# A change to a kernel

A Trainium2 kernel in Tile. Each change is traced through the code before it is run; then its result is given, and at the end why.

## The inputs

From the reference program:

~~~python
D_MODEL = 1024
BATCH = 1
SEQ = 2048
DEPTH = 1
DEC_BATCH = 8
DEC_SEQ = 4
PAST_LEN = 16384
PAGE_SIZE = 128
D_MIX = D_MODEL
GLA_HEADS = 4
GLA_DV = (D_MIX // 2) // GLA_HEADS
GLA_DK = GLA_DV // 2
GLA_KW = GLA_HEADS * GLA_DK
GLA_VW = GLA_HEADS * GLA_DV
GLA_GATE_RANK = 16
GLA_GATE_TAU = 16.0
SSD_INNER = D_MIX - GLA_VW
SSD_HEAD_DIM = 64
SSD_HEADS = SSD_INNER // SSD_HEAD_DIM
SSD_GROUPS = 2
SSD_STATE = 128
SSD_CONV = 4
SSD_CONV_CH = SSD_INNER + 2 * SSD_GROUPS * SSD_STATE
CHUNK = 64
MEM_LEN = 256
XA_HEADS = 4
XA_HEAD_DIM = D_MODEL // XA_HEADS
D_FF = -(-8 * D_MODEL // (3 * 256)) * 256
IN_SIZES = (GLA_KW, GLA_KW, GLA_VW, GLA_VW, GLA_GATE_RANK, SSD_INNER, SSD_CONV_CH, SSD_HEADS)
IN_COLS = sum(IN_SIZES)
EPS = 1e-6
kernel_name = 'hymba_gla_ssd_xmem_step'
~~~

The reference program's inputs, by name, type and shape:

~~~text
x_prompt: float32 [1, 2048, 1024]
x_sample: float32 [8, 4, 1024]
mem_prompt: float32 [1, 256, 1024]
state_gla: float32 [1, 8, 4, 64, 128]
state_ssm: float32 [1, 8, 8, 64, 128]
state_conv: float32 [1, 8, 3, 1024]
cache_mem_k: float32 [1, 8, 256, 4, 256]
cache_mem_v: float32 [1, 8, 256, 4, 256]
ln_mix_pre: float32 [1, 1024]
ln_mix_post: float32 [1, 1024]
w_in: float32 [1, 1024, 3096]
gla_gate_w2: float32 [1, 16, 256]
gla_gate_b: float32 [1, 256]
gla_norm_w: float32 [1, 128]
ssd_conv_w: float32 [1, 4, 1024]
ssd_conv_b: float32 [1, 1024]
ssd_dt_bias: float32 [1, 8]
ssd_A_log: float32 [1, 8]
ssd_D: float32 [1, 8]
ssd_norm_w: float32 [1, 512]
w_out: float32 [1, 1024, 1024]
ln_xa_pre: float32 [1, 1024]
ln_xa_post: float32 [1, 1024]
mem_norm_w: float32 [1, 1024]
w_xq: float32 [1, 1024, 1024]
w_xk: float32 [1, 1024, 1024]
w_xv: float32 [1, 1024, 1024]
w_xo: float32 [1, 1024, 1024]
ln_ffn_pre: float32 [1, 1024]
ln_ffn_post: float32 [1, 1024]
w_gate: float32 [1, 1024, 2816]
w_up: float32 [1, 1024, 2816]
w_down: float32 [1, 2816, 1024]
~~~

## The kernel

This version passes the check below. Parts that the changes do not touch are left out, as marked.

~~~python
from collections import deque
from contextlib import ExitStack
import numpy as np
import concourse.bass as bass
import concourse.tile as tile
from concourse import mybir
from concourse._compat import with_exitstack
from concourse.masks import make_identity
F32 = mybir.dt.float32
F32R = mybir.dt.float32r
I32 = mybir.dt.int32
# ... lines 12 to 17 stand in the diff
BT = 512
CH = 128
NS = 32
NR = 8
FF = 2816
FT = FF // P
EPS = 1e-6
MEM = 256
AHEAD = 40
COLS = dict(gmix=KT, gxa=KT, gff=KT, gmem=KT, gate_b=2, glaw=1, convw=32, convb=8, dtb=8, alog=8, Dh=8, D=4, ssd_w=4)
def f(ap):
    return ap.bitcast(F32)
@with_exitstack
def hymba_kernel(ctx: ExitStack, tc: tile.TileContext, a: dict, o: dict, dbg: dict | None = None):
# ... lines 32 to 36 left out
    const = ctx.enter_context(tc.tile_pool(name="const", bufs=1))
    sctx = ctx.enter_context(ExitStack())
    samp = sctx.enter_context(tc.tile_pool(name="samp", bufs=1, side="right"))
    small = ctx.enter_context(tc.tile_pool(name="small", bufs=4))
    wctx = ctx.enter_context(ExitStack())
    wp = wctx.enter_context(tc.tile_pool(name="wp", bufs=2))
# ... lines 43 to 45 left out
    def mxt():
        return mx.tile([P, 512], F32, name="mx")
    def acct():
        return acc.tile([P, 512], F32, name="acc")
    side, back = deque(), deque()
    def step(q):
        while q:
            try:
                next(q[0])
                return
            except StopIteration:
                q.popleft()
    def drain(q):
        while q:
            step(q)
    NJ = seq // 256
    mixT = tc.dram_tile([NJ, P, 2048], F32, name="mixT")
    def cload(name, shape, src, eng=None):
# ... lines 64 to 66 left out
    ident = const.tile([P, P], F32, name="ident")
# ... lines 68 to 81 left out
    gmix, gxa, gff, gmem, gate_b, glaw, convb, dtb, alog, Dh, Dw, ssdw = (
        cv[n] for n in ("gmix", "gxa", "gff", "gmem", "gate_b", "glaw", "convb", "dtb", "alog", "Dh", "D", "ssd_w"))
    convw = cv["convw"].rearrange("p (i j) -> p i j", j=4)
    last = [None]
    def wload(src, pieces=1, pool=None, raws=None):
        raw = (raws or wp).tile([P, 1024], F32, name="wraw", bufs=2)
        nc.sync.dma_start(out=raw, in_=src)
        hi, lo = ((pool or wp).tile([P, 1024], F32R, name=n, bufs=1 if pool else 3) for n in ("whi", "wlo"))
        w = 1024 // pieces
        with tc.high_priority(offset=AHEAD):
# ... lines 92 to 96 left out
    def three(ps, wh, wl, ah, al, start, stop, more=False):
        nc.tensor.matmul(ps, lhsT=wh, rhs=ah, start=start, stop=False, skip_group_check=more)
        nc.tensor.matmul(ps, lhsT=wh, rhs=al, start=False, stop=False, skip_group_check=more)
        nc.tensor.matmul(ps, lhsT=wl, rhs=ah, start=False, stop=stop, skip_group_check=more)
    def rstd_of(ss, n, width, rows=P, cols=1):
        ms = small.tile([P, 8], F32, name="ms")
        nc.vector.tensor_scalar(ms[:rows, :cols], ss, 1.0 / width, EPS, op0=ALU.mult, op1=ALU.add)
        rs = small.tile([P, 8], F32, name=n)
        nc.gpsimd.tensor_tensor(out=rs[:rows, :cols], in0=ms[:rows, :cols], in1=nhalf[:rows, :cols], op=ALU.pow)
        return rs
# ... lines 107 to 117 left out
        nc.scalar.activation(e, e, AF.Exp, scale=-1.0)
# ... lines 119 to 131 left out
        for j, ps in enumerate(pss):
            nc.scalar.activation(t[:, j], ps[:, 0:w], AF.Abs, bias=gate_b[:, j:j + 1])
            nc.vector.tensor_scalar(out[:, j], ps[:, 0:w], gate_b[:, j:j + 1], 0.0, op0=ALU.add, op1=ALU.min)
        nc.scalar.activation(t, t, AF.Exp, scale=-1.0)
        nc.scalar.activation(t, t, AF.Ln, bias=1.0)
# ... lines 137 to 145 left out
    pa1 = lctx.enter_context(tc.tile_pool(name="pa1", bufs=1, reuse_waits="tile"))
    actx = ExitStack()
    def right_pool(name):
        return actx.enter_context(tc.tile_pool(name=name, bufs=1, side="right", reuse_waits="tile"))
# ... lines 150 to 157 left out
    nxt = deque()
# ... lines 159 to 166 left out
            sss = small.tile([P, 8], F32, name="ss")
# ... lines 168 to 176 left out
        ss = small.tile([P, 8], F32, name="ss")
# ... lines 178 to 191 left out
        rs = rstd_of(ss[:, 0:4], "rs", D, cols=4)
        if has_s:
            nc.vector.tensor_copy(rcol[:, 0:4], rs[:, 0:4])
        ps = mxt()
# ... lines 196 to 211 left out
        sx = None
        if has_s:
            sx = pa1.tile([P, 8, NS], F32, name="sx")
# ... lines 215 to 223 left out
        for kt in range(KT):
# ... lines 225 to 244 left out
    for _ in tokens(0):
# ... lines 246 to 276 left out
    def memory():
      with ExitStack() as mctx:
        pm = mctx.enter_context(tc.tile_pool(name="pm", bufs=1, side="right"))
# ... lines 280 to 284 left out
        def load(q):
            r = mt_([P, 2, MEM], "memr", bufs=2)
            nc.scalar.dma_start(out=r, in_=a["memT"][q * 2 * P:(q + 1) * 2 * P].rearrange("(k p) m -> p k m", p=P))
            raws.append(r)
        def parts(q):
            r = raws[q]
            for k in range(2):
                kt = 2 * q + k
                nc.scalar.activation(mh[:, kt], r[:, k], AF.Copy, scale=gmem[:, kt:kt + 1])
                nc.vector.scalar_tensor_tensor(ml[:, kt], r[:, k], gmem[:, kt:kt + 1], f(mh)[:, kt], op0=ALU.mult, op1=ALU.subtract)
# ... lines 295 to 297 left out
        order = mctx.enter_context(ExitStack())
        order.enter_context(tc.issue_after(last[0].ins))
        ss = mt_([P, 2], "mss")
# ... lines 301 to 310 left out
        rs = rstd_of(ss[:, 0:2], "rs", D, cols=2)
        ps = mxt()
# ... lines 313 to 391 left out
    def block(b):
# ... lines 393 to 395 left out
        xh, xl, sx = xst.pop(b)
# ... lines 397 to 402 left out
        def pieces(pss):
            if has_s:
                return [(pss[0][:, 0:272], 0, 272, False), (pss[1][:, 0:240], 272, 512, False), (pss[1][:, 240:272], 0, 32, True)]
            return [(pss[0], 0, 512, False)]
# ... lines 407 to 454 left out
        for pp, lo, hi, of_s in fm_narrow(12):
# ... lines 456 to 462 left out
        drain(side)
# ... lines 464 to 499 left out
        bb = pa.tile([P, 4, BT], F32, name="bd")
# ... lines 501 to 561 left out
        drain(side)
# ... lines 563 to 565 left out
        if has_s:
            side.append(s_turn(s_z, psv, pa.tile([P, 512], F32, name="xdt")[:NS]))
            drain(back)
# ... lines 569 to 578 left out
        def turned(first, c, y):
            ps = mxt()
            for j in range(4):
                nc.tensor.transpose(ps[:, j * P:(j + 1) * P], y[:, j * P:(j + 1) * P], ident)
            if c % 2 == 0:
                mts[first] = pa2.tile([P, 2, 4, CH], F32, name="mt", bufs=2)
            m = mts[first][:, c % 2]
            if first:
                for j in range(4):
                    nc.scalar.activation(m[:, j], ps[:, j * P:(j + 1) * P], AF.Copy, scale=ssdw[:, j:j + 1])
            else:
                nc.scalar.activation(m, ps.rearrange("p (j t) -> p j t", t=CH), AF.Copy, scale=glaw)
            if c % 2 == 1:
                nc.scalar.dma_start(out=mixT[b * (NCH // 2) + c // 2].rearrange("p (h k t) -> p h k t", h=2, t=CH)[:, :, first:first + 4], in_=mts[first])
# ... lines 593 to 650 left out
            ss = small.tile([P, 8], F32, name="ss")
# ... lines 652 to 674 left out
        pg, psv = tm(1)
# ... lines 676 to 712 left out
        drain(side)
        if b + 1 < NB:
            drain(nxt)
# ... lines 716 to 755 left out
            ss = small.tile([P, 8], F32, name="ss")
# ... lines 757 to 770 left out
    drain(back)
# ... lines 772 to 781 left out
    hX = tc.dram_tile([seq, D], F32, name="hX")
    hXs = tc.dram_tile([NS, D], F32, name="hXs")
    sm2 = {}
    def sample_mixer():
      mixS, rsel, rmk = (sm2[n] for n in ("mixS", "rsel", "rmk"))
      with ExitStack() as mctx:
        pm = mctx.enter_context(tc.tile_pool(name="sm", bufs=1, side="right", reuse_waits="tile"))
# ... lines 789 to 1002 left out
            ss = small.tile([P, 8], F32, name="ss")
# ... lines 1004 to 1031 left out
    def residual(parts, ss, rows, xs, of=None):
        st = small.tile([P, 8], F32, name="st", bufs=2)
        nc.vector.tensor_tensor(st[:rows, 0:1], ss[:rows, 0:1], ss[:rows, 1:2], op=ALU.add)
        rs = rstd_of(st[:rows, 0:1], "rs", D, rows=rows)
        for m, x, s in zip(parts, xs, of or parts):
            nc.vector.scalar_tensor_tensor(m[:rows], s[:rows], rs[:rows, 0:1], x[:rows], op0=ALU.mult, op1=ALU.add)
# ... lines 1038 to 1041 left out
    half = lambda t: [t[:, 0:512], t[:, 512:1024]]
# ... lines 1043 to 1062 left out
        ps = mxt()
        for kt in range(KT):
# ... lines 1065 to 1073 left out
    def samples():
        nonlocal ps_
        yield from sample_mixer()
        with tc.tile_pool(name="ps", bufs=1, side="right", reuse_waits="tile") as ps_:
            for st in (s_mix, s_query, s_attend, s_out):
                yield from st()
    def s_mix():
        m = ps_.tile([NS, D], F32, name="s_h")
        ss = small.tile([P, 8], F32, name="s_sq", bufs=1)
# ... lines 1083 to 1087 left out
        ss = small.tile([P, 8], F32, name="ss")
        nc.scalar.activation(hn, m, AF.Square, accum_out=ss[:NS, 0:1])
        rs = rstd_of(ss[:NS, 0:1], "rs", D, rows=NS)
# ... lines 1091 to 1101 left out
    def s_attend():
        q = sv["qT"]
        psc = mxt()
        for r in range(NR):
            qm = ps_.tile([P, KT, NS], F32, name="sqm", bufs=1)
            nc.vector.tensor_tensor(qm, q, sm2["rmk"][:, r].rearrange("p s t -> p (s t)").unsqueeze(1).broadcast_to([P, KT, NS]), op=ALU.mult)
            for kt in range(KT):
                hd = kt // 2
# ... lines 1110 to 1116 left out
        nm = small.tile([P, 8], F32, name="nm")
        sm = small.tile([P, 8], F32, name="sm")
# ... lines 1119 to 1124 left out
        ps = mxt()
        for mt in range(2):
            nc.tensor.transpose(ps[:, mt * P:(mt + 1) * P], p[:, mt * P:(mt + 1) * P], ident)
        pT = ps_.tile([P, 8, NS], F32, name="spT", bufs=1)
# ... lines 1129 to 1144 left out
        ps = mxt()
# ... lines 1146 to 1153 left out
        ss = small.tile([P, 8], F32, name="s_sq", bufs=1)
# ... lines 1155 to 1162 left out
    accA = ctx.enter_context(tc.tile_pool(name="accA", bufs=2, space=PSUM))
    accB = ctx.enter_context(tc.tile_pool(name="accB", bufs=1, space=PSUM))
    accC = ctx.enter_context(tc.tile_pool(name="accC", bufs=1, space=PSUM))
    pf, praw, pst = (ctx.enter_context(tc.tile_pool(name=n, bufs=1, reuse_waits="tile")) for n in ("pf", "praw", "pst"))
    rctx, xctx = (ctx.enter_context(ExitStack()) for _ in range(2))
# ... lines 1168 to 1174 stand in the diff
        for g in list(posts):
            try:
                next(g)
            except StopIteration:
                posts.remove(g)
    NU = FT // 2
    xp = tc.dram_tile([7, NJ, P, 512], F32, name="xp")
    xps = tc.dram_tile([7, P, 2 * NS], F32, name="xps")
    xq = tc.dram_tile([NJ, P, 2048], F32, name="xq")
    pT = tc.dram_tile([NJ, P, 2048], F32, name="pT")
    aT = tc.dram_tile([NJ, P, NU, 512], F32, name="aT")
    wT = tc.dram_tile([4, P, NU, 512], F32, name="wT")
    yp = tc.dram_tile([NJ, P, 2048], F32, name="yp")
    BLOCKS = [list(range(j, min(j + 3, NJ))) for j in range(0, NJ, 3)]
    PARTS = [(0, 2), (2, 3), (5, 3), (8, 3)]
    AT = {"C11": 0, "C12": 1, "C21": 2, "C22": 3}
# ... lines 1191 to 1196 stand in the diff
        nc.vector.tensor_tensor(b(t, 1), b(b2, 1), b(t, 0), op=ALU.subtract)
        yield
        nc.vector.tensor_tensor(b(b2, 0), b(b2, 1), b(b2, 0), op=ALU.subtract)
        nc.vector.tensor_tensor(b(b1, 1), b(b1, 1), b(t, 1), op=ALU.subtract)
    def pieces(w, b1, b2, t, dst):
        def put(i, t, at):
            nc.gpsimd.dma_start(out=dst(i), in_=t[:, at * w:(at + 1) * w])
        put(0, b1, 0)
        put(1, b1, 1)
        put(5, b2, 1)
        for _ in sums(w, b1, b2, t):
            put(3, t, 0)
            put(2, t, 1)
            yield
        put(4, b2, 0)
        put(6, b1, 1)
# ... lines 1213 to 1232 stand in the diff
    def weight_sums(src, dst, u):
        b1, b2, t = (stage() for _ in range(3))
        for n, b in enumerate((b1, b2)):
            nc.sync.dma_start(out=b, in_=src(n))
        yield
        yield
        for _ in sums(512, b1, b2, t):
            nc.gpsimd.dma_start(out=dst[0][:, u], in_=t[:, 0:512])
            nc.gpsimd.dma_start(out=dst[1][:, u], in_=t[:, 512:1024])
            yield
# ... lines 1243 to 1329 stand in the diff
        srcs = [wd(0, 0), wd(0, 1), ts(1), ts(0), ts(2), wd(1, 1), ts(3)]
        def part(i, k0, k1):
# ... lines 1332 to 1341 stand in the diff
        ws = NS // 2 if blk == len(BLOCKS) - 1 else 0
        w = n * P + ws
        by = lambda r: r[:, 0:4 * w].rearrange("p (k w) -> p k w", w=w)
        def part(i, n0, n1):
# ... lines 1346 to 1412 stand in the diff
    def rows(j, m):
        return slice((2 * j + m) * P, (2 * j + m + 1) * P)
    def add_rows(t, src):
        nc.gpsimd.dma_start(out=t, in_=src, accum_op=ALU.add)
    def rstd_rows(ss):
        st = small.tile([P, 8], F32, name="sq3", bufs=4)
        nc.vector.tensor_tensor(st[:, 0:1], ss[:, 0:1], ss[:, 1:2], op=ALU.add)
        return rstd_of(st[:, 0:1], "rs", D)
    def scaled(y, rs, ga):
        nc.vector.scalar_tensor_tensor(y, y, rs[:, 0:1], ga, op0=ALU.mult, op1=ALU.mult)
    def pause(n):
# ... lines 1424 to 1434 stand in the diff
            if name in KEEP or name == "C21":
                nc.scalar.copy(t, ps)
            else:
                nc.vector.tensor_tensor(t, ps, t, op=ALU.add)
# ... lines 1439 to 1513 stand in the diff
            if i not in sg:
                sg[i] = pg.tile([P, 384], F32, name="sg", bufs=5)
            t = sg[i][:, 0:w]
            if name in KEEP:
                nc.scalar.copy(t, ps[:, 0:w])
            elif name == "C21":
# ... lines 1520 to 1526 stand in the diff
        js = BLOCKS[blk]
        n = len(js)
        og = pg.tile([P, 1536], F32, name="og")[:, 0:n * 512].rearrange("p (j q c) -> p j q c", q=4, c=P)
        by = lambda x: x[:, 0:n * P].rearrange("p (j c) -> p j c", c=P)
        def ev(name, ps):
            if name in KEEP:
                t = t3[KEEP[name]] = pg.tile([P, 384], F32, name="t", bufs=3)
                nc.scalar.copy(t[:, 0:w], ps[:, 0:w])
                return
            i = AT[name]
            s = sg[i]
            t = ps
            if name != "C21":
                t = t3[name]
                nc.vector.tensor_tensor(t[:, 0:w], ps[:, 0:w], t[:, 0:w], op=ALU.add)
            nc.vector.tensor_tensor(og[:, :, i], by(t), by(s), op=ALU.mult)
            if w > n * P:
                nc.vector.tensor_tensor(s_f[:, 2 * u + i // 2, i % 2], t[:, n * P:w], s[:, n * P:w], op=ALU.mult)
# ... lines 1545 to 1594 stand in the diff
        ss = small.tile([P, 8], F32, name="s_sq", bufs=1)
        ws = deque()
        def load(i):
            if i < 2 * FT:
                n, kt = divmod(i, FT)
                w = pd.tile([P, 512], F32, name="w", bufs=3)
                nc.sync.dma_start(out=w, in_=a["w_down"][n, kt // 2, :, (kt % 2) * 512:(kt % 2 + 1) * 512])
                ws.append(w)
# ... lines 1603 to 1605 left out
        for n in range(2):
            ps = mxt()
            for kt in range(FT):
                load(n * FT + kt + 2)
                g0 = (kt % 4) * 32
                nc.tensor.matmul(ps[g0:g0 + 32], lhsT=s_f[:, kt].rearrange("p h t -> p (h t)"), rhs=ws.popleft(),
                                 start=kt < 4, stop=kt >= FT - 4, tile_position=(0, g0))
# ... lines 1613 to 1632 stand in the diff
            return res_g(i)
# ... lines 1634 to 1647 stand in the diff
        rate[:] = RATES[kind]
        if kind == "o":
            gain_row(px, "ln_mix_post")
            for u in range(4):
                aux.append(weight_sums(lambda n, u=u: flat2(wqk)[n, u], wX[1], u))
        if kind == "s":
            for u in range(4):
                aux.append(weight_sums(lambda n, u=u: flat2(wvo)[n, u], wX[2], u))
        if kind == "v":
            gain_row(px, "ln_xa_post")
        if kind == "g":
            if i == 0:
                pg = fctx.enter_context(tc.tile_pool(name="pg", bufs=1, reuse_waits="tile"))
            for u in range(NU):
# ... lines 1662 to 1673 stand in the diff
        samp2 = ctx.enter_context(tc.tile_pool(name="samp2", bufs=1, side="right", reuse_waits="tile"))
        sm2["mixS"] = samp2.tile([P, 8, NS], F32, name="mixS")
        sm2["rsel"] = samp2.tile([NS, NR], F32, name="rsel")
# ... lines 1677 to 1758 stand in the diff
def _tm(w):
    k, n = w.shape
    return np.ascontiguousarray(w.reshape(k // 256, 2, P, n // 512, 512).transpose(3, 0, 2, 1, 4)).reshape(n // 512, k // 256, P, 1024)
def _quads(w):
# ... lines 1763 to 1810 left out
def kernel(**inputs):
# ... lines 1812 to 1826 left out
    got = r.results[0]
    return tuple(np.ascontiguousarray(t) for t in unlay({n: got[f"out_{n}_dram"] for n in outs}, seq))
~~~

## The check

Each version is built for the chip and then run in the instruction-level simulator with its race detector on. The run must end, and the outputs must be finite and agree with the reference within bounds. A version can fail by a data race, a semaphore race, a deadlock, NaN or inf, wrong values, a read of memory that it has not written, or a refusal by the build. The simulator fills memory that was never written with NaN and refuses most reads of bytes that still belong to an earlier tile. Tile gives a tile its slot at its first write; tiles of one tag take their slots in the order in which the code first writes them, while other ready work may be reordered; a deadlock over slots is found when the kernel is built. The race detector takes semaphore waits and drains, with what follows from them, as order. Queue order serves between TensorE's matmuls and transposes, except in the row-tile case below; on another engine it does not order a compute instruction's write after an earlier compute instruction's read, whatever the distance. It also counts as data races, when nothing orders them, two engines on one PSUM bank and 32-partition quadrant, reads included; two matmuls from different row tiles of one tiling mode into one bank and quadrant; and two Pool instructions in which different Q7 cores both read or both write the same 16 partitions, the cores being counted from each operand's start partition. A wait on an engine's compute instruction covers its earlier compute instructions. Most reads of SBUF or PSUM bytes last written under another tensor's name are refused, padding included.

## Change 1, to the kernel above

~~~diff
--- before.py
+++ after.py
@@ -12,6 +12,7 @@
 AF = mybir.ActivationFunctionType
 ALU = mybir.AluOpType
 PSUM = bass.MemoryType.PSUM
+ENGINES = {getattr(mybir.EngineType, n) for n in ("PE", "DVE", "Activation", "Pool", "SP")}
 P = 128
 D = 1024
 KT = D // P
@@ -1168,7 +1169,6 @@
     rp = rctx.enter_context(tc.tile_pool(name="rx", bufs=1, reuse_waits="tile"))
     px = xctx.enter_context(tc.tile_pool(name="px", bufs=1, side="right", reuse_waits="tile"))
     RW = 2048
-    YB = 6
     pg = pd = samp2 = s_f = None
     posts = []
     def tick():
@@ -1191,6 +1191,21 @@
     KEEP = {"p0": "C11", "p2": "C12", "p3": "C22"}
     def stage():
         return pst.tile([P, 1024], F32, name="st", bufs=3)
+    chain, seen = {}, [None]
+    def pin(loose=False):
+        traced = nc.cur_bb.bb.instructions
+        k = len(traced)
+        new = []
+        while k and traced[k - 1] is not seen[0]:
+            k -= 1
+            new.append(traced[k])
+        for i in reversed(new):
+            if loose or i.engine not in ENGINES or not i.name.startswith("I-"):
+                continue
+            if i.engine in chain:
+                tc.add_manual_dep(i, chain[i.engine], mybir.DependencyInfo(mybir.DependencyClass.NoSync, mybir.DependencyReason.DATA), reason="order of issue")
+            chain[i.engine] = i.name
+        seen[0] = traced[len(traced) - 1]
     def sums(w, b1, b2, t):
         b = lambda t, i: t[:, i * w:(i + 1) * w]
         nc.vector.tensor_tensor(b(t, 0), b(b2, 0), b(b1, 0), op=ALU.subtract)
@@ -1213,20 +1228,25 @@
     def sample_chunk():
         cw = NS // 2
         w = 4 * cw
-        t = [stage() for _ in range(3)]
+        t = [samp2.tile([P, 2 * w], F32, name=f"sx{i}") for i in range(3)]
         for half in range(2):
-            h = pg.tile([P, D], F32, name="h")
+            h = pg.tile([P, D], F32, name="h", bufs=1)
             nc.sync.dma_start(out=h[:cw], in_=hXs[half * cw:(half + 1) * cw])
+            yield
+            yield
             ss = small.tile([P, 8], F32, name="ss")
             for n in range(2):
                 junk = mxt()
                 nc.scalar.activation(junk[:cw], h[:cw, n * 512:(n + 1) * 512], AF.Square, accum_out=ss[:cw, n:n + 1])
             nc.vector.tensor_tensor(ss[:cw, 2:3], ss[:cw, 0:1], ss[:cw, 1:2], op=ALU.add)
             rs = rstd_of(ss[:cw, 2:3], "rs", D, rows=cw)
+            yield
             nc.vector.tensor_scalar(h[:cw], h[:cw], rs[:cw, 0:1], None, op0=ALU.mult)
+            yield
             ps = mxt()
             for kt in range(KT):
                 nc.tensor.transpose(ps[:, kt * cw:(kt + 1) * cw], h[:cw, kt * P:(kt + 1) * P], ident[:cw, :cw])
+            yield
             nc.vector.tensor_tensor(t[half][:, 0:2 * w].rearrange("p (k t) -> p k t", t=cw), ps[:, 0:2 * w].rearrange("p (k t) -> p k t", t=cw),
                                     gff.unsqueeze(2).broadcast_to([P, KT, cw]), op=ALU.mult)
         yield from pieces(w, *t, lambda i: xps[i])
@@ -1243,87 +1263,93 @@
         nc.gpsimd.dma_start(out=dst[2][:, u], in_=b2[:, 0:512])
         nc.gpsimd.dma_start(out=dst[3][:, u], in_=b1[:, 512:1024])
         yield
-    def unit(got, src, n):
-        w = n * P
-        raw = praw.tile([P, 2048], F32, name="raw", bufs=2)
-        q = src(raw)
-        t = {}
-        def op(out, x, y, o):
-            t[out] = pf.tile([P, 512], F32, name="sum", bufs=2)[:, 0:w].rearrange("p (k c) -> p k c", c=P)
+    TURN = [0, 1, 3, 2, 5, 4, 6]
+    class Unit:
+        def __init__(self, src, n):
+            self.w = n * P
+            self.q = src(praw.tile([P, 2048], F32, name="raw", bufs=2))
+            self.t, self.got = {}, {}
+        def op(self, out, x, y, o):
+            t, q = self.t, self.q
+            t[out] = pf.tile([P, 512], F32, name="sum", bufs=2)[:, 0:self.w].rearrange("p (k c) -> p k c", c=P)
             x, y = (q[i] if isinstance(i, int) else t[i] for i in (x, y))
             nc.vector.tensor_tensor(t[out], x, y, op=o)
-        def parts(v):
+        def hi(self, i):
+            if i == 1:
+                self.op("S1", 2, 3, ALU.add)
+            if i == 3:
+                self.op("S2", "S1", 0, ALU.subtract)
+            if i == 2:
+                self.op("S4", 1, "S2", ALU.subtract)
+            if i == 5:
+                self.op("S3", 0, 2, ALU.subtract)
+            v = {0: self.q[0], 1: self.q[1], 6: self.q[3]}
+            v = v[i] if i in v else self.t[{3: "S1", 2: "S2", 5: "S4", 4: "S3"}[i]]
+            w = self.w
             s = pf.tile([P, 1024], F32R, name="s", bufs=4)
             hi, lo = s[:, 0:w], s[:, 512:512 + w]
             h3, l3 = (x.rearrange("p (k c) -> p k c", c=P) for x in (hi, lo))
             nc.scalar.activation(h3, v, AF.Copy)
-            nc.vector.tensor_tensor(l3, v, f(h3), op=ALU.subtract)
-            got.append((hi, lo))
-        yield
-        op("S1", 2, 3, ALU.add)
-        parts(q[0])
-        yield
-        op("S2", "S1", 0, ALU.subtract)
-        parts(q[1])
-        yield
-        parts(t["S2"])
-        yield
-        parts(t["S1"])
-        op("S4", 1, "S2", ALU.subtract)
-        yield
-        op("S3", 0, 2, ALU.subtract)
-        parts(t["S3"])
-        yield
-        parts(t["S4"])
-        yield
-        parts(q[3])
-        yield
-    def unit_x(got, src, j):
+            self.got[i] = hi, lo
+            return lambda: nc.vector.tensor_tensor(l3, v, f(h3), op=ALU.subtract)
+    def unit_x(src, j):
         def load(raw):
             nc.sync.dma_start(out=raw, in_=src[j])
             v = raw.rearrange("p (h u e t) -> p h u e t", h=2, e=2, t=P)
             return [v[:, i // 2, :, i % 2] for i in range(4)]
-        return unit(got, load, 4)
-    def unit_g(got, u, m):
+        return Unit(load, 4)
+    def unit_g(u, m):
         def load(raw):
             nc.sync.dma_start(out=raw, in_=a["w_gu"][m, u].rearrange("p q c -> p (q c)"))
             return [raw[:, i * 512:(i + 1) * 512].rearrange("p (k c) -> p k c", c=P) for i in range(4)]
-        return unit(got, load, 4)
-    def unit_d(got, p, j):
+        return Unit(load, 4)
+    def unit_d(p, j):
         u0, n = PARTS[p]
         def load(raw):
             r = raw[:, 0:n * 512]
             nc.sync.dma_start(out=r, in_=aT[j][:, u0:u0 + n].rearrange("p u c -> p (u c)"))
             v = r.rearrange("p (u e h t) -> p u e h t", e=2, h=2, t=P)
             return [v[:, :, i % 2, i // 2] for i in range(4)]
-        return unit(got, load, n)
-    res = [None] * 7
-    made = [0]
-    ring = [7, None]
-    def room():
-        k = made[0] % ring[0]
-        made[0] += 1
-        return (ring[1] if k == 7 else rp).tile([P, 2 * RW], F32R, name=f"r{k}")
-    def residents(loads):
-        flat = [(i, ld) for i in range(7) for ld in loads[i]]
-        q = deque()
-        def ld(k):
-            if k < len(flat):
-                q.append(flat[k][1](stage()))
-        for k in range(3):
-            ld(k)
-        yield
-        for k, (i, _) in enumerate(flat):
-            if k == 0 or flat[k - 1][0] != i:
-                r = room()
-                hi, lo = r[:, 0:RW], r[:, RW:2 * RW]
-            for v, at in q.popleft():
-                nc.scalar.activation(at(hi), v, AF.Copy)
-                nc.vector.tensor_tensor(at(lo), v, f(at(hi)), op=ALU.subtract)
-            ld(k + 3)
-            if k + 1 == len(flat) or flat[k + 1][0] != i:
-                res[i] = hi, lo
-                yield
+        return Unit(load, n)
+    made, ring = [0], [7, None]
+    inside, spent = {}, set()
+    class Pieces:
+        def __init__(self, k, loads):
+            self.k, self.at, self.full = k, {}, set()
+            self.flat = [(i, n + 1 == len(loads[i]), ld) for i in TURN for n, ld in enumerate(loads[i])]
+            self.n, self.lo, self.q = 0, None, deque()
+        def load(self):
+            n = self.n + len(self.q)
+            if n < len(self.flat):
+                self.q.append(self.flat[n][2](stage()))
+        def smaller(self):
+            if self.lo:
+                self.lo()
+                self.lo = None
+                i, end, _ = self.flat[self.n - 1]
+                if end:
+                    self.full.add(i)
+                self.load()
+        def done(self):
+            return self.n == len(self.flat) and not self.lo
+        def step(self):
+            self.smaller()
+            if self.n == len(self.flat):
+                return
+            i, _, _ = self.flat[self.n]
+            if i not in self.at:
+                k = made[0] % ring[0]
+                if k in inside and inside[k] not in spent:
+                    return
+                made[0] += 1
+                inside[k] = self.k, i
+                r = (ring[1] if k == 7 else rp).tile([P, 2 * RW], F32R, name=f"r{k}")
+                self.at[i] = r[:, 0:RW], r[:, RW:2 * RW]
+            v, at = self.q.popleft()
+            hi, l = (at(r) for r in self.at[i])
+            nc.scalar.activation(hi, v, AF.Copy)
+            self.lo = lambda: nc.vector.tensor_tensor(l, v, f(hi), op=ALU.subtract)
+            self.n += 1
     def res_w(w, t, u0, n):
         wd = lambda h, e: w[h, u0:u0 + n, :, e * 512:(e + 1) * 512].rearrange("u p c -> p u c")
         ts = lambda i: t[i][:, u0:u0 + n]
@@ -1332,10 +1358,10 @@
             def load(t):
                 v = t[:, 0:(k1 - k0) * 512]
                 nc.sync.dma_start(out=v.rearrange("p (k c) -> p k c", c=512), in_=srcs[i][:, k0:k1])
-                return [(v, lambda r: r[:, k0 * 512:k1 * 512])]
+                return v, lambda r: r[:, k0 * 512:k1 * 512]
             return load
         cuts = [(0, 2), (2, n)] if n > 2 else [(0, n)]
-        return residents([[part(i, *c) for c in cuts] for i in range(7)]), 512
+        return [[part(i, *c) for c in cuts] for i in range(7)], 512
     def res_g(blk):
         js = BLOCKS[blk]
         n = len(js)
@@ -1346,67 +1372,18 @@
             def load(t):
                 v = t[:, 0:(n1 - n0) * 512]
                 nc.sync.dma_start(out=v.rearrange("p (j c) -> p j c", c=512), in_=xp[i, js[n0]:js[n0] + n1 - n0].rearrange("j p c -> p j c"))
-                return [(v.rearrange("p (j k c) -> p k j c", k=4, c=P), lambda r: by(r)[:, :, n0 * P:n1 * P].rearrange("p k (j c) -> p k j c", c=P))]
+                return v.rearrange("p (j k c) -> p k j c", k=4, c=P), lambda r: by(r)[:, :, n0 * P:n1 * P].rearrange("p k (j c) -> p k j c", c=P)
             return load
         def sample_part(i):
             def load(t):
                 v = t[:, 0:4 * ws]
                 nc.sync.dma_start(out=v, in_=xps[i])
-                return [(v.rearrange("p (k c) -> p k c", c=ws), lambda r: by(r)[:, :, n * P:w])]
+                return v.rearrange("p (k c) -> p k c", c=ws), lambda r: by(r)[:, :, n * P:w]
             return load
         cuts = [(0, 2), (2, n)] if n > 2 else [(0, n)]
-        return residents([[part(i, *c) for c in cuts] + ([sample_part(i)] if ws else []) for i in range(7)]), w
-    tail = [None]
-    rate, due = [0, 0], [0, 0]
-    aux = deque()
-    def group(got, n, w, ev, nxt_):
-        def product(ps, i, start, rs):
-            (sh, sl), (rh, rl) = got[i], rs[i]
-            for k in range(n):
-                ks, c = slice(k * P, (k + 1) * P), slice(k * w, (k + 1) * w)
-                three(ps[:, 0:w], sh[:, ks], sl[:, ks], rh[:, c], rl[:, c], start and k == 0, k == n - 1, not start)
-        def after():
-            for q in nxt_:
-                step(q)
-            tick()
-            for i, q in enumerate((back, aux)):
-                due[i] += rate[i]
-                while due[i] >= 10:
-                    due[i] -= 10
-                    step(q)
-        A = accA.tile([P, 512], F32, name="accA")
-        product(A, 0, True, res)
-        ev("p0", A)
-        after()
-        if tail[0]:
-            tail[0]()
-        B = accB.tile([P, 512], F32, name="accB")
-        product(B, 1, True, res)
-        ev("C11", B)
-        after()
-        product(A, 2, False, res)
-        ev("p2", A)
-        after()
-        C = accC.tile([P, 512], F32, name="accC")
-        product(C, 3, True, res)
-        ev("p3", C)
-        after()
-        product(A, 4, False, res)
-        ev("C22", A)
-        after()
-        product(C, 5, False, res)
-        ev("C12", C)
-        after()
-        mine = list(res)
-        def last(between=None):
-            product(A, 6, False, mine)
-            if between:
-                between()
-            ev("C21", A)
-            after()
-            tail[0] = None
-        tail[0] = last
+        return [[part(i, *c) for c in cuts] + ([sample_part(i)] if ws else []) for i in range(7)], w
     gain = {}
+    later = []
     def gain_row(pool, src):
         gain[src] = pool.tile([P, D], F32, name="ga")
         nc.sync.dma_start(out=gain[src], in_=a[src].broadcast_to([P, D]))
@@ -1424,11 +1401,11 @@
         for _ in range(n):
             yield
     def quads(j, post, squares):
-        y, ss = {}, {}
+        y, ss, both = {}, {}, {}
         def ev(name, ps):
             m, n = divmod(AT[KEEP.get(name, name)], 2)
             if m not in y:
-                y[m] = px.tile([P, D], F32, name="y", bufs=YB)
+                y[m] = px.tile([P, D], F32, name="y", bufs=5)
                 if squares:
                     ss[m] = small.tile([P, 8], F32, name="sq2", bufs=8)
             t = half(y[m])[n]
@@ -1439,75 +1416,79 @@
             if name in KEEP:
                 return
             if squares:
-                nc.scalar.activation(mxt() if name == "C22" else ps, t, AF.Square, accum_out=ss[m][:, n:n + 1])
+                later.append(lambda: nc.scalar.activation(mxt(), t, AF.Square, accum_out=ss[m][:, n:n + 1]))
             if name in ("C12", "C21"):
-                posts.append(post(j, m, y, ss))
+                posts.append(post(j, m, y[m], ss.get(m), both))
         return ev
-    def turned_to(src, dst, by=None):
+    def turned(u, by=None):
+        ps = [mxt(), mxt()]
+        for kt in range(KT):
+            nc.tensor.transpose(ps[kt // 4][:, kt % 4 * P:(kt % 4 + 1) * P], u[:, kt * P:(kt + 1) * P], ident)
         for n in range(2):
-            ps = mxt()
-            for kk in range(4):
-                kt = 4 * n + kk
-                nc.tensor.transpose(ps[:, kk * P:(kk + 1) * P], src[:, kt * P:(kt + 1) * P], ident)
-            d = half(dst)[n]
+            d = half(u)[n]
             if by is None:
-                nc.scalar.copy(d, ps)
+                nc.scalar.copy(d, ps[n])
             elif n == 0:
                 for kk in range(4):
-                    nc.scalar.activation(d[:, kk * P:(kk + 1) * P], ps[:, kk * P:(kk + 1) * P], AF.Copy, scale=by[:, kk:kk + 1])
+                    nc.scalar.activation(d[:, kk * P:(kk + 1) * P], ps[n][:, kk * P:(kk + 1) * P], AF.Copy, scale=by[:, kk:kk + 1])
             else:
-                nc.vector.tensor_tensor(d.rearrange("p (k t) -> p k t", t=P), ps.rearrange("p (k t) -> p k t", t=P),
+                nc.vector.tensor_tensor(d.rearrange("p (k t) -> p k t", t=P), ps[n].rearrange("p (k t) -> p k t", t=P),
                                         by[:, 4:8].unsqueeze(2).broadcast_to([P, 4, P]), op=ALU.mult)
     def after_rows(j, m, y, ss, ga, x):
+        yield
+        yield
         rs = rstd_rows(ss)
         yield
         scaled(y, rs, gain[ga])
         add_rows(y, x[rows(j, m)])
         yield from pause(4)
         nc.gpsimd.dma_start(out=hX[rows(j, m)], in_=y)
-        u = px.tile([P, D], F32, name="u", bufs=2)
         s2 = small.tile([P, 8], F32, name="ss")
-        nc.scalar.activation(u, y, AF.Square, accum_out=s2[:, 0:1])
-        rs = rstd_of(s2[:, 0:1], "rs", D)
-        yield
+        for n in range(2):
+            nc.scalar.activation(mxt(), half(y)[n], AF.Square, accum_out=s2[:, n:n + 1])
+        yield
+        rs = rstd_rows(s2)
+        yield
+        u = px.tile([P, D], F32, name="u", bufs=3)
         nc.scalar.activation(u, y, AF.Copy, scale=rs[:, 0:1])
         yield
-        yield
         return u
-    def after_mix(j, m, y, ss):
-        u = yield from after_rows(j, m, y[m], ss[m], "ln_mix_post", a["x"])
-        turned_to(u, y[m])
-        yield
-        nc.gpsimd.dma_start(out=xq[j][:, m * D:(m + 1) * D], in_=y[m])
-    def after_scores(j, m, y, _):
-        y = y[m]
+    def after_mix(j, m, y, ss, _):
+        u = yield from after_rows(j, m, y, ss, "ln_mix_post", a["x"])
+        turned(u)
+        yield
+        nc.gpsimd.dma_start(out=xq[j][:, m * D:(m + 1) * D], in_=u)
+    def after_scores(j, m, y, *_):
         yv = y.rearrange("p (h m) -> p h m", m=MEM)
         sm = small.tile([P, 8], F32, name="sm")
         nm = small.tile([P, 8], F32, name="nm")
+        yield
         nc.vector.tensor_reduce(nm[:, 0:4], yv, axis=mybir.AxisListType.X, op=ALU.max, negate=True)
-        yield
-        for hd in range(4):
-            nc.scalar.activation(yv[:, hd], yv[:, hd], AF.Exp, bias=nm[:, hd:hd + 1], accum_out=sm[:, hd:hd + 1])
+        for h0 in (0, 2):
+            yield
+            for hd in (h0, h0 + 1):
+                nc.scalar.activation(yv[:, hd], yv[:, hd], AF.Exp, bias=nm[:, hd:hd + 1], accum_out=sm[:, hd:hd + 1])
         yield
         nc.vector.reciprocal(sm[:, 0:4], sm[:, 0:4])
-        u = px.tile([P, D], F32, name="u", bufs=2)
-        for hd in range(4):
+        u = px.tile([P, D], F32, name="u", bufs=3)
+        for hd in (1, 3, 0, 2):
             t = u[:, hd * MEM:(hd + 1) * MEM]
             if hd % 2:
+                nc.vector.tensor_scalar(t, yv[:, hd], sm[:, hd:hd + 1], None, op0=ALU.mult)
+            else:
                 nc.scalar.activation(t, yv[:, hd], AF.Copy, scale=sm[:, hd:hd + 1])
-            else:
-                nc.vector.tensor_scalar(t, yv[:, hd], sm[:, hd:hd + 1], None, op0=ALU.mult)
-        yield
-        yield
-        turned_to(u, y)
-        yield
-        nc.gpsimd.dma_start(out=pT[j][:, m * D:(m + 1) * D], in_=y)
-    def after_values(j, m, y, ss):
-        u = yield from after_rows(j, m, y[m], ss[m], "ln_xa_post", hX)
-        turned_to(u, y[m], gff)
+        yield
+        yield
+        turned(u)
+        yield
+        nc.gpsimd.dma_start(out=pT[j][:, m * D:(m + 1) * D], in_=u)
+    def after_values(j, m, y, ss, both):
+        u = yield from after_rows(j, m, y, ss, "ln_xa_post", hX)
+        turned(u, gff)
+        both[m] = u
         if m:
             yield
-            yield from pieces(512, y[0], y[1], px.tile([P, D], F32, name="u", bufs=2), lambda i: xp[i, j])
+            yield from pieces(512, both[0], u, stage(), lambda i: xp[i, j])
     def evac_gate(sg, w):
         def ev(name, ps):
             i = AT[KEEP.get(name, name)]
@@ -1520,7 +1501,7 @@
                 nc.scalar.activation(t, ps[:, 0:w], AF.Silu)
             else:
                 nc.vector.tensor_tensor(t, ps[:, 0:w], t, op=ALU.add)
-                nc.scalar.activation(t, t, AF.Silu)
+                later.append(lambda: nc.scalar.activation(t, t, AF.Silu))
         return ev
     def evac_up(sg, w, blk, u):
         t3 = {}
@@ -1545,50 +1526,48 @@
             if name == "C21":
                 nc.gpsimd.dma_start(out=aT[js[0]:js[0] + n, :, u].rearrange("j p c -> p j c"), in_=og.rearrange("p j q c -> p j (q c)"))
         return ev
-    def after_last(j, m, y):
+    def after_down(j, m, y):
         add_rows(y, yp[j][:, m * D:(m + 1) * D])
-        yield from pause(5)
+        yield from pause(6)
         ss = small.tile([P, 8], F32, name="sq2", bufs=8)
         for n in range(2):
             nc.scalar.activation(mxt(), half(y)[n], AF.Square, accum_out=ss[:, n:n + 1])
+        yield
         rs = rstd_rows(ss)
         yield
         scaled(y, rs, gain["ln_ffn_post"])
         add_rows(y, hX[rows(j, m)])
         yield from pause(5)
         nc.gpsimd.dma_start(out=o["y"][rows(j, m)], in_=y)
-    def evac_d(p, j):
-        y = pd.tile([P, 2048], F32, name="y", bufs=4)
+    def evac_d(p, j, z, h):
+        y = {}
         final = p == len(PARTS) - 1
-        last = final and j == NJ - 1
-        if last:
-            ss = [small.tile([P, 8], F32, name="sq2", bufs=8) for _ in range(2)]
-            hs = pd.tile([P, 2048], F32, name="y", bufs=4)
-            nc.sync.dma_start(out=y, in_=yp[j])
-            nc.sync.dma_start(out=hs.rearrange("p (m c) -> p m c", m=2), in_=hX[2 * j * P:(2 * j + 2) * P].rearrange("(m p) c -> p m c", p=P))
+        ss = [small.tile([P, 8], F32, name="sq2", bufs=8) for _ in range(2)] if z else None
         def ev(name, ps):
-            i = AT[KEEP.get(name, name)]
-            t = y[:, i * 512:(i + 1) * 512]
-            if not last and (name in KEEP or name == "C21"):
-                nc.scalar.copy(t, ps)
+            m, n = divmod(AT[KEEP.get(name, name)], 2)
+            if m not in y:
+                y[m] = pd.tile([P, D], F32, name="y", bufs=7)
+            t = half(y[m])[n]
+            if name in KEEP or name == "C21":
+                if z:
+                    nc.vector.tensor_tensor(t, ps, half(z[m])[n], op=ALU.add)
+                else:
+                    nc.scalar.copy(t, ps)
             else:
                 nc.vector.tensor_tensor(t, ps, t, op=ALU.add)
             if name in KEEP:
                 return
-            if last:
-                m, n = divmod(i, 2)
+            if z:
                 nc.scalar.activation(mxt() if name == "C22" else ps, t, AF.Square, accum_out=ss[m][:, n:n + 1])
                 nc.vector.tensor_tensor(t, t, half(gain["ln_ffn_post"])[n], op=ALU.mult)
-                if name in ("C12", "C21"):
-                    r = y[:, m * D:(m + 1) * D]
-                    residual([r], ss[m], P, [hs[:, m * D:(m + 1) * D]])
-                    nc.sync.dma_start(out=o["y"][rows(j, m)], in_=r)
-            elif final:
-                if name in ("C12", "C21"):
-                    m = i // 2
-                    posts.append(after_last(j, m, y[:, m * D:(m + 1) * D]))
-            elif name == "C21":
-                nc.gpsimd.dma_start(out=yp[j], in_=y, **(dict(accum_op=ALU.add) if p else {}))
+            if name in ("C12", "C21"):
+                if z:
+                    residual([y[m]], ss[m], P, [h[m]])
+                    nc.sync.dma_start(out=o["y"][rows(j, m)], in_=y[m])
+                elif final:
+                    posts.append(after_down(j, m, y[m]))
+                else:
+                    nc.gpsimd.dma_start(out=yp[j][:, m * D:(m + 1) * D], in_=y[m], **(dict(accum_op=ALU.add) if p else {}))
         return ev
     def samples_down():
         m = pd.tile([P, D], F32, name="m")[:NS]
@@ -1613,20 +1592,29 @@
                 yield
             t = m[:, n * 512:(n + 1) * 512]
             fold(t, ps)
+            yield
             nc.scalar.activation(ps[:NS], t, AF.Square, accum_out=ss[:NS, n:n + 1])
+            yield
             nc.vector.tensor_tensor(t, t, half(gain["ln_ffn_post"])[n][:NS], op=ALU.mult)
             yield
-        h = pd.tile([P, 2048], F32, name="y", bufs=4)[:NS, 0:D]
+        h = pd.tile([P, D], F32, name="y", bufs=7)[:NS]
         nc.sync.dma_start(out=h, in_=hXs)
         yield
+        yield
         residual([m], ss, NS, [h])
+        yield
         nc.sync.dma_start(out=o["ys"], in_=m[:NS])
         yield
     passes = [(kind, 0, list(range(NJ))) for kind in "osv"]
     passes += [("g", b, [(u, m) for u in range(NU) for m in range(2)]) for b in range(len(BLOCKS))]
     passes += [("d", p, list(range(NJ))) for p in range(len(PARTS))]
-    RATES = {"o": (0, 4), "s": (0, 4), "v": (0, 0), "g": (4, 4), "d": (0, 2)}
+    RATES = {"o": (0, 9), "s": (0, 9), "v": (0, 0), "g": (5, 4), "d": (0, 8)}
+    rate, due = [0, 0], [0, 0]
+    aux = deque()
     flat2 = lambda w: w.rearrange("n u p k c -> n u p (k c)")
+    work = [(k, g, len(gs) - n) for k, (_, _, gs) in enumerate(passes) for n, g in enumerate(gs)]
+    begins = [n == 0 or work[n - 1][0] != k for n, (k, _, _) in enumerate(work)]
+    XG, GD = 3, 3 + len(BLOCKS)
     def stays(k):
         kind, i, _ = passes[k]
         if kind == "g":
@@ -1634,14 +1622,12 @@
         if kind == "d":
             return res_w(a["w_down"], wT, *PARTS[i])
         return res_w(*{"o": (a["w_out"], wX[0]), "s": (flat2(wqk), wX[1]), "v": (flat2(wvo), wX[2])}[kind], 0, 4)
-    def unit_of(k, g):
-        got = []
-        kind, i, _ = passes[k]
-        if kind == "g":
-            return got, deque([unit_g(got, *g)])
-        if kind == "d":
-            return got, deque([unit_d(got, i, g)])
-        return got, deque([unit_x(got, {"o": mixT, "s": xq, "v": pT}[kind], g)])
+    units = {}
+    def load_unit(n):
+        if n < len(work):
+            k, g, _ = work[n]
+            kind, i, _ = passes[k]
+            units[n] = unit_g(*g) if kind == "g" else unit_d(i, g) if kind == "d" else unit_x({"o": mixT, "s": xq, "v": pT}[kind], g)
     def enter(k):
         nonlocal pg, pd
         kind, i, _ = passes[k]
@@ -1662,12 +1648,12 @@
                 if u % (len(BLOCKS) - 1) == i:
                     aux.append(weight_sums(lambda n, u=u: a["w_down"][n, u], wT, u))
         if kind == "d" and i == 0:
-            tail[0]()
             fctx.close()
             pd = ctx.enter_context(tc.tile_pool(name="pd", bufs=1, reuse_waits="tile"))
             gain_row(pd, "ln_ffn_post")
             aux.append(samples_down())
             ring[:] = 8, pd
+            made[0] = 7
     def leave_attention():
         nonlocal samp2, s_f
         xctx.close()
@@ -1677,82 +1663,137 @@
         sm2["rmk"] = samp2.tile([P, NR, NR, 4], F32, name="rmk")
         s_f = samp2.tile([P, FT, 2, NS // 2], F32, name="s_f")
         back.append(samples())
+        back.append(sample_chunk())
     def before_loads(k):
         kind, i, _ = passes[k]
-        drain(aux)
+        if kind != "d":
+            drain(aux)
         if kind == "g" and i + 2 == len(BLOCKS):
+            pin()
             drain(back)
-            drain(deque([sample_chunk()]))
-    fctx = ctx.enter_context(ExitStack())
-    work = [(k, g, len(gs) - n) for k, (_, _, gs) in enumerate(passes) for n, g in enumerate(gs)]
-    XG = 3
-    loads, width = stays(0)
-    ready = deque([loads])
-    got, first = unit_of(*work[0][:2])
-    while first or ready:
-        step(ready)
-        step(first)
-    nxt = unit_of(*work[1][:2])
-    step(nxt[1])
+            pin(True)
     def change_rooms():
         nonlocal rp, RW
         rctx.close()
         RW = 1536
         made[0] = 0
+        inside.clear()
         rp = ctx.enter_context(tc.tile_pool(name="rf", bufs=1, reuse_waits="tile"))
-        for _ in range(3):
-            step(ready)
-    evs = {}
-    for n, (k, g, left) in enumerate(work):
-        kind, i, gs = passes[k]
-        if k == XG and left == len(gs):
-            tail[0](change_rooms)
-            while ready:
-                step(ready)
-        if left == len(gs):
-            enter(k)
-        w = width
-        after_ = unit_of(*work[n + 2][:2]) if n + 2 < len(work) else None
-        todo = [nxt[1]] if nxt else []
-        if left == 2 and kind != "d":
-            before_loads(k)
-        if k + 1 < len(passes):
-            if left == 2:
-                loads, width_ = stays(k + 1)
-                ready = deque([loads])
-                step(ready)
-            if left == 1:
-                width = width_
-                if k + 1 != XG:
-                    todo.append(ready)
-        if kind == "g":
-            u, m = g
-            if m == 0:
-                sg = {}
-                ev = evac_gate(sg, w)
+    order = []
+    for n, (k, _, _) in enumerate(work):
+        first = [(n, 0)]
+        if n:
+            first.insert(0 if begins[n] and k in (XG, GD) else 1, (n - 1, 6))
+        order += first + [(n, i) for i in TURN[1:6]]
+    order.append((len(work) - 1, 6))
+    NAMES = {0: "p0", 1: "C11", 2: "p2", 3: "p3", 4: "C22", 5: "C12", 6: "C21"}
+    fctx = ctx.enter_context(ExitStack())
+    seen[0] = nc.cur_bb.bb.instructions[len(nc.cur_bb.bb.instructions) - 1]
+    ahead_ = 4
+    lo = [None]
+    def part(e):
+        if lo[0]:
+            lo[0]()
+            lo[0] = None
+            n, i = order[e - 1]
+            if i == 6:
+                load_unit(n + 2)
+        if e < len(order):
+            n, i = order[e]
+            lo[0] = units[n].hi(i)
+    def pieces_of(k):
+        loads, width[k] = stays(k)
+        p = Pieces(k, loads)
+        for _ in range(2 if k == XG else 3):
+            p.load()
+        return p
+    width = {}
+    now, coming = pieces_of(0), None
+    load_unit(0)
+    load_unit(1)
+    for e in range(ahead_):
+        now.step()
+        now.step()
+        part(e)
+    evs, banks, held = {}, {}, {}
+    z = h = None
+    for e, (n, i) in enumerate(order):
+        k, g, left = work[n]
+        kind, b, gs = passes[k]
+        if i == 0:
+            cur = n
+            if begins[n]:
+                if coming:
+                    now, coming = coming, None
+                enter(k)
+            held[n] = now
+            w = width[k]
+            if kind == "g":
+                if g[1] == 0:
+                    sg = {}
+                evs[n] = evac_gate(sg, w) if g[1] == 0 else evac_up(sg, w, b, g[0])
+            elif kind == "d":
+                if n + 1 == len(work):
+                    z, h = [stage(), stage()], [stage(), pd.tile([P, D], F32, name="m")]
+                    for m in range(2):
+                        nc.sync.dma_start(out=z[m], in_=yp[g][:, m * D:(m + 1) * D])
+                        nc.sync.dma_start(out=h[m], in_=hX[rows(g, m)])
+                evs[n] = evac_d(b, g, z, h)
             else:
-                ev = evac_up(sg, w, i, u)
-            group(got, 4, w, ev, todo)
-        elif kind == "d":
-            ev = evs.pop(n) if n in evs else evac_d(i, g)
-            if n + 1 < len(work):
-                evs[n + 1] = evac_d(passes[work[n + 1][0]][1], work[n + 1][1])
-            group(got, PARTS[i][1], 512, ev, todo)
-        else:
-            ev = quads(g, *{"o": (after_mix, "ln_mix_post"), "s": (after_scores, None), "v": (after_values, "ln_xa_post")}[kind])
-            group(got, 4, 512, ev, todo)
+                evs[n] = quads(g, *{"o": (after_mix, True), "s": (after_scores, False), "v": (after_values, True)}[kind])
+            if left == 2 and k + 1 < len(passes):
+                before_loads(k)
+                coming = pieces_of(k + 1)
+        nt = PARTS[b][1] if kind == "d" else 4
+        w = width[k]
+        if i == 0:
+            banks[n, "A"] = accA.tile([P, 512], F32, name="accA")
+        if i == 1:
+            banks[n, "B"] = accB.tile([P, 512], F32, name="accB")
+        if i == 3:
+            banks[n, "C"] = accC.tile([P, 512], F32, name="accC")
+        ps = banks[n, {1: "B", 3: "C", 5: "C"}.get(i, "A")]
+        while i not in held[n].full:
+            held[n].step()
+        (sh, sl), (rh, rl) = units[n].got[i], held[n].at[i]
+        start = i in (0, 1, 3)
+        for kt in range(nt):
+            ks, c = slice(kt * P, (kt + 1) * P), slice(kt * w, (kt + 1) * w)
+            three(ps[:, 0:w], sh[:, ks], sl[:, ks], rh[:, c], rl[:, c], start and kt == 0, kt == nt - 1, not start)
+        if i == 6 and n + 1 < len(work) and begins[n + 1] and k + 1 == XG:
+            change_rooms()
+            for _ in range(4):
+                coming.step()
+        if left == 1:
+            spent.add((k, i))
+        evs[n](NAMES[i], ps)
+        todo, later[:] = list(later), []
+        for fn in todo:
+            fn()
+        part(e + ahead_)
+        p = coming if work[cur][2] == 1 and work[cur][0] + 1 != XG else now if begins[cur] else None
+        if p:
+            p.step()
+            if k == XG and begins[cur]:
+                p.step()
+        tick()
+        if kind == "d" or not coming and now.done():
+            due[1] += rate[1]
+            while due[1] >= 10:
+                due[1] -= 10
+                step(aux)
+        pin()
+        due[0] += rate[0]
+        while due[0] >= 10:
+            due[0] -= 10
+            step(back)
+        pin(True)
         if samp2 is None and k == XG and not posts:
             leave_attention()
-        if nxt:
-            drain(nxt[1])
-            got = nxt[0]
-        if after_:
-            step(after_[1])
-        nxt = after_
-    tail[0]()
     while posts:
         tick()
     drain(aux)
+    pin()
 def _fm(w):
     k, n = w.shape
     return np.ascontiguousarray(w.reshape(k // P, P, n // P, P).transpose(2, 1, 0, 3)).reshape(n // P, P, k)
~~~

### Trace

1. Hunks in order:
- ENGINES set added; YB dropped.
- `pin` adds NoSync edges per engine.
- `sample_chunk` takes three `sx{i}` tiles from `samp2` instead of stages, with more yields.
- `unit` becomes class `Unit` (tags raw 2, sum 2, s 4); `residents` becomes `Pieces` with `inside`/`spent`; `group` goes away.
- `quads`: y bufs 6 to 5, squares go to `later`. `turned` writes back into u (bufs 3) through two mx banks.
- `evac_gate` defers Silu. `evac_d` uses y [P, 1024] bufs 7, plus z and h for the last unit.
- `samples_down` gets new yields; the rates change.
- The main loop runs over `order`, with the product of piece 6 delayed past the next unit's piece 0.

2. Algebra of the new order. `TURN = [0, 1, 3, 2, 5, 4, 6]`. Bank A takes 0, 2, 4, 6; B takes 1; C takes 3, 5. "C12" needs p2 kept first, and 2 precedes 5. "C22" needs p3, and 3 precedes 4. The old `got` order was q0, q1, S2, S1, S3, S4, q3; the map `{3: "S1", 2: "S2", 5: "S4", 4: "S3"}` with 0, 1, 6 gives the same indices. `start = i in (0, 1, 3)` starts each bank once. Two A banks are alive at (n,0), since (n-1,6) follows; accA has bufs=2 and A(n-2) ended a unit earlier.

3. Does slot reuse run ahead of the last reader, which a pinned order would turn into a deadlock? For `s`, iteration e traces product e, then `part(e + ahead_)`, which takes tile e+4: bufs=4 suffices. For `sum`, S4 is the third tile, taken in hi(2); S1's last reader is the `lo` of piece 3, run at the head of that same `part`. S3 likewise follows the `lo` of piece 2. For `raw`, `load_unit(n + 2)` comes after the `lo` of (n,6). All hold.

4. Tag y, bufs=5. Event times: unit n's y0 is written first at 7n, y1 at 7n+3; the posts start at 7n+5 and 7n+8. `after_rows` reads y last on its tenth tick: 7n+14 and 7n+17. The fifth tile after y0 is unit n+2's y1 at 7n+17; the fifth after y1 is unit n+3's y0 at 7n+21. Both readers are traced earlier. Tag u, bufs=3, in `after_values`: taken at 7n+14 and 7n+17, and used until `pieces` ends at 7n+20. The third successor of u0 comes at 7n+24. It fits.

5. Stage, bufs=3, in the v pass. `pieces_of(XG)` loads only two at event 154, so the third slot serves `after_values` (unit 20 at 159, unit 22 at 173). `smaller` runs `lo` and only then `load`, so pieces never hold more than two. `weight_sums` needs three, but steps only under `not coming and now.done()`, and `drain(aux)` precedes `pieces_of`. No cycle.

6. Could XG's first loads read xp before it is written in program order? Block 0 is j = 0..2; unit 18's last put is traced at 7*18+20 = 146, before 154. xq[0] for the s pass is loaded near event 47, unit 0's write long before. Block 2's xps follows `drain(back)`, which contains `sample_chunk` behind `samples()`. wX and wT sums are drained before their pieces load.

7. Can `while i not in held[n].full` spin on an unspent room? From o to s, room 0 is spent at the last unit's event 0 and `p.step()` follows in that iteration; the two cuts of piece 0 fill within the seven events. For GD the ring is the suspicion: `enter` sets `made[0] = 7`, and coming steps happen before it with ring 7. PARTS[0] is (0, 2), so there is one cut and seven pieces. With cur on the last g unit there are eight events: (n,0), (n-1,6), (n,1), (n,3), (n,2), (n,5), (n,4), (n,6). The second finds room 1 unspent and returns; the other seven fill rooms 0 to 6. All are taken before `enter`, so 7 is then the right next room. The next d pass takes rooms 7, 0, 1, 2, 3, 4, 5: room 7 is new, from `pd`, and the others are each spent in the preceding pass's last unit.

8. `change_rooms` comes after the product (23,6) is traced, clears `inside`, and RW becomes 1536 = 4*384 = 3*512. Four steps then fill piece 0 (hi, lo and hi, lo) before (24,0).

9. `evac_gate`'s sg, bufs=5: the next gate's p0 takes the fifth while C21 of the up unit is still to read one; sg0 was freed at C11. `later` runs straight after `evs[n]`, before `tick`, so squares precede the post, and each closure holds its own t, m, n.

10. The d pass. y is 7 tiles; `after_down` ends on tick 14: 7n+18 and 7n+21; reuse comes at 7n+24 and 7n+28, still sound with `samples_down`'s h taking one. In the last unit z takes two stages and h one, plus "m". p = 3's pieces are finished by then, and `samples_down` traced its last read of m well before. z is added once per quadrant: at the KEEP names and at C21. The Square into ps is on B, C or finished A; C22 uses mxt because A still takes piece 6.

11. Space: px was 24+8+4 KiB and is 20+12+4, equal. pd's y falls from 32 to 28 KiB. samp2 grows by 3*512 B; small. Operands are legal: no Pool access to PSUM is added.

12. `pin` walks back to `seen[0]` by identity and links each instruction to its engine's predecessor. Every wait found above points to an earlier-traced instruction, so the chains close no cycle. `back` work is left loose and depends only on earlier work. Whether the instruction list returns the same objects each time is builder behaviour that is not printed.

13. Weighed: no printed line yields a race, since Tile derives the semaphores from these accesses and only NoSync edges are added. The riskiest new access is the room ring at the g-to-d border, closed by the single cut of PARTS[0] and by `spent`; next is the third stage slot in the v pass, closed by `2 if k == XG else 3`. The forecast is a pass, with the remaining risk in a slot deadlock under the pinned order.

Verdict before the run: it passes the check (chance of passing: 72 in 100).

### Result

The version passed the check. It also gave the right result on a Trainium2 chip.

## Why change 1 passed

A near version deadlocked:

~~~text
DeadlockException: Deadlock detected!
Tile y_8664 (needed by I-8666, InstTensorCopy from kernel.py::1412) is waiting for a slot of tag 'y' (without tag= or offset=, a tile's tag is its name) of pool 'px' (bufs=4); all of that tag's slots are held by y_8346, y_8395, y_8489, y_8562.
Tile raw_8783 (needed by I-8784, InstDMACopy from kernel.py::1298) is waiting for a slot of tag 'raw' (without tag= or offset=, a tile's tag is its name) of pool 'praw' (bufs=2); all of that tag's slots are held by raw_8427, raw_8594.
If the tiles on a line above must be live at the same time, raise bufs= for their tag or give some of them another tag.
  line 1861, in kernel: with tile.TileContext(nc) as tc:
~~~

From that version to this one (the hunks that bear on the fault; 7 others are left out):

~~~diff
--- before.py
+++ after.py
@@ -1405,5 +1406,5 @@
             m, n = divmod(AT[KEEP.get(name, name)], 2)
             if m not in y:
-                y[m] = px.tile([P, D], F32, name="y", bufs=4)
+                y[m] = px.tile([P, D], F32, name="y", bufs=5)
                 if squares:
                     ss[m] = small.tile([P, 8], F32, name="sq2", bufs=8)
@@ -1443,10 +1444,11 @@
         yield from pause(4)
         nc.gpsimd.dma_start(out=hX[rows(j, m)], in_=y)
-        u = px.tile([P, D], F32, name="u", bufs=4)
         s2 = small.tile([P, 8], F32, name="ss")
-        nc.scalar.activation(u, y, AF.Square, accum_out=s2[:, 0:1])
-        yield
-        rs = rstd_of(s2[:, 0:1], "rs", D)
-        yield
+        for n in range(2):
+            nc.scalar.activation(mxt(), half(y)[n], AF.Square, accum_out=s2[:, n:n + 1])
+        yield
+        rs = rstd_rows(s2)
+        yield
+        u = px.tile([P, D], F32, name="u", bufs=3)
         nc.scalar.activation(u, y, AF.Copy, scale=rs[:, 0:1])
         yield
@@ -1469,5 +1471,5 @@
         yield
         nc.vector.reciprocal(sm[:, 0:4], sm[:, 0:4])
-        u = px.tile([P, D], F32, name="u", bufs=4)
+        u = px.tile([P, D], F32, name="u", bufs=3)
         for hd in (1, 3, 0, 2):
             t = u[:, hd * MEM:(hd + 1) * MEM]
@@ -1694,13 +1696,14 @@
             lo[0]()
             lo[0] = None
+            n, i = order[e - 1]
+            if i == 6:
+                load_unit(n + 2)
         if e < len(order):
             n, i = order[e]
             lo[0] = units[n].hi(i)
-            if i == 6:
-                load_unit(n + 2)
     def pieces_of(k):
         loads, width[k] = stays(k)
         p = Pieces(k, loads)
-        for _ in range(3):
+        for _ in range(2 if k == XG else 3):
             p.load()
         return p
~~~

The tightest place is tag `y` of `px`. `pin` chains each engine's instructions in trace order, and `tick()` is traced before that `pin()`. A y slot's last reader must therefore be traced before the ACT write that reuses the slot.

Counting events from 1, unit n first writes y0 at 7n (unit 0 at event 1) and y1 at 7n+3. The posts start at 7n+5 and 7n+8. `after_rows` last reads y on its tenth tick, at 7n+14 and 7n+17, in `nc.scalar.activation(u, y, AF.Copy, ...)`.

With `bufs=4`, y0 of unit n+2 needs y0's slot at 7n+14. There `evs[n]` traces the `nc.scalar.copy` before `tick()` traces that read, so ACT must copy before the read that frees the slot. The message shows this: y_8664, needed by an InstTensorCopy, waits on four held tiles. With `bufs=5` the reuses come at 7n+17 and 7n+21, after both reads. Cutting u to `bufs=3` keeps `px` at 36 KiB.

The raw_8783 line is likely a consequence: with ACT stopped, later `hi` copies cannot release raw_8427. The moved `load_unit` also traces the load after piece 6's `lo`; that move alone was not run. The rule comes from the code's `pin`, and the message confirms it.

The trace in hindsight. The forecast was right. Step 4 decided it: it put the last y read on the tenth tick (7n+14, 7n+17) and the reuse with `bufs=5` at 7n+17 and 7n+21. Both recount correctly with events numbered from 1. No step that the forecast rests on was found false. Step 8 is loose in its count: `step` runs the pending `lo` and then the next `hi`, so the third step already completes piece 0, and the third and fourth also begin piece 1. Step 13 ranks the room ring and the stage slots as riskiest; the near version's message names y and raw instead, which steps 4 and 3 had closed. Step 12 left open whether `seen[0]` is matched by identity; the pass shows that the build gets through with `pin` as written. Step 10's claim that "m" is last read "well before" depends partly on left-out yields in `samples_down`.

To carry over. When a change pins each engine's instructions to trace order, count for every rotating tag whether the last reader of the slot is traced before the write that reuses it. Within one loop iteration, check which of the two is traced first.
